# A change to a kernel

A Trainium2 kernel in raw Bass. Each change is traced through the code before it is run; then its result is given, and at the end why.

## The inputs

From the reference program:

~~~python
D_MODEL = 1024
BATCH = 1
SEQ = 256
DEPTH = 1
CHUNK = 64
Q_BLOCK = 128
SB_HEADS = 8
SB_HEAD_DIM = 64
DA_HEADS = 4
DA_HEAD_DIM = 64
SB_WIDTH = SB_HEADS * SB_HEAD_DIM
DA_WIDTH = DA_HEADS * 2 * DA_HEAD_DIM
IN_WIDTH = 3 * SB_WIDTH + 3 * DA_WIDTH
N_BRANCH = 2
ROPE_THETA = 500000.0
ROPE_DIM = DA_HEAD_DIM // 4
D_FF = ((8 * D_MODEL // 3 + 255) // 256) * 256
EPS = 1e-6
NEG_INF = -1e30
DEPTH_2 = 2
N_A = DEPTH_2 // 2
N_B = DEPTH_2 - N_A
RMS_EPS = 1e-6
FOX_HEADS = 16
FOX_HEAD_DIM = D_MODEL // FOX_HEADS
FOX_WIDTH = FOX_HEADS * FOX_HEAD_DIM
MLA_HEADS = 16
MLA_NOPE = 64
MLA_ROPE = 32
MLA_V = 64
KV_RANK = 4 * MLA_V
Q_RANK = 12 * MLA_V
ROPE_THETA_2 = 10000.0
D_FF_2 = ((8 * D_MODEL // 3 + 255) // 256) * 256
_drawn_inputs = setup_inputs
def setup_inputs(seed=0):
    out = dict(first_inputs(seed))
    for name, value in second_inputs(seed + 1).items():
        if name != "x":
            out[name + "_2"] = value
    return out
def setup_inputs(seed=0):
    import zlib
    import numpy as np
    out = dict(_drawn_inputs(seed))
    spreads = {}
    factors = {'g_q': 4.433,
     'g_k': 5.702,
     'lam_q1': 8.0,
     'lam_k2': 2.751,
     'g_sub': 4.644,
     'b_gate': 8.0,
     'g_ffn': 3.568,
     'attn_norm_2': 6.24,
     'ffn_norm_2': 3.477,
     'kv_norm_2': 8.0,
     'ckv_norm_2': 8.0,
     'cq_norm_2': 8.0,
     'final_norm_2': 2.785}
    for name, (base, spread) in spreads.items():
        noise = np.random.default_rng([zlib.crc32(name.encode()), seed]).standard_normal(out[name].shape)
        drawn = base * np.exp(spread * noise) if base else spread * noise
        out[name] = __import__('jax').numpy.asarray(drawn.astype(out[name].dtype))
    for name, factor in factors.items():
        out[name] = (out[name] * factor).astype(out[name].dtype)
    return out
~~~

## The kernel

This version passes the check below. Parts that the changes do not touch are left out, as marked.

~~~python
from contextlib import ExitStack
import numpy as np
import concourse.bass as bass
from concourse import mybir
P = 128
TOK = 256
D = 1024
NC = D // P
DFF = ((8 * D // 3 + 255) // 256) * 256
NG = DFF // 256
SLAB = 1024
SLOTS = 6
# ... lines 13 to 17 left out
HEADS = 16
# ... lines 19 to 22 left out
FOX = FFN1 + 6 * NG
FOXO = FOX + 24
FFN2 = FOXO + 8
DQ = FFN2 + 6 * NG
KVA = DQ + 6
G0 = KVA + 3
# ... lines 29 to 34 stand in the diff
NSLAB = FFN3 + 6 * NG
V_GAIN = 0
V_BGATE = 64
V_CKV = 80
V_CQ = 82
V_GQ = 88
# ... lines 41 to 56 left out
C_SIN = 2048
C_COLS = 2304
C_END = 2307
# ... lines 60 to 62 left out
MLA_STEPS = "V0 V1 R1 A1 B1 R2 A2 B2 R3 A3 B3".split()
MLA_ROWS = len(MLA_STEPS)
MLA_AT = {2 * k: k for k in range(8)}
MLA_LAST = 14
def trunk(nc, xT_d, slab_d, vec_d, con_d, pos_d, out_d):
    f32, f32r, i32 = mybir.dt.float32, mybir.dt.float32r, mybir.dt.int32
    ALU, ACT = mybir.AluOpType, mybir.ActivationFunctionType
    with ExitStack() as ctx:
        def sb(name, shape, dt=f32):
            return ctx.enter_context(nc.sbuf_tensor(name, shape, dt))
        def sem(name):
            return ctx.enter_context(nc.semaphore(name))
        stage = sb("stage", [P, SLOTS, SLAB])
        w_hi = sb("w_hi", [P, SLOTS, SLAB], f32r)
# ... lines 77 to 83 left out
        con = sb("con", [P, C_END])
        rB = sb("rB", [P, TOK])
# ... lines 86 to 92 left out
        sumsq = sb("sumsq", [P, TOK])
        q_cos = sb("q_cos", [P, TOK])
        q_sin = sb("q_sin", [P, TOK])
        soft_s = sb("soft_s", [P, 2, 384])
        soft_p = sb("soft_p", [P, 2, 384])
        soft_t = sb("soft_t", [P, 2, 384])
        tmp = sb("tmp", [P, 6, TOK])
# ... lines 100 to 112 left out
        mla_q, mla_k = chunks(arena, 0, 16), chunks(arena, 4096, 16)
        mla_v = span(arena, 8192, 2048).rearrange("p (t n) -> p t n", t=2)
        eps_v = span(arena, 8192, TOK)
        k_rope = span(arena, 3840, TOK)
# ... lines 117 to 128 left out
        b_hi, b_lo = chunks(arena_r, 4096, 8), chunks(arena_r, 6144, 8)
# ... lines 130 to 141 left out
        in_x = [sem(f"in_x{i}") for i in range(4)]
        in_gain, in_vec, in_con, in_pos, out_done = (sem(n) for n in ("in_gain", "in_vec", "in_con", "in_pos", "out_done"))
        half_hi, half_lo = ([sem(f"{n}{i}") for i in range(2)] for n in ("half_hi", "half_lo"))
        warm_ready = sem("warm_ready")
        loaded = [sem(f"loaded{i}") for i in range(SLOTS)]
        hi_made, lo_made, slab_done = sem("hi_made"), sem("lo_made"), sem("slab_done")
        x_ready, ahi_ready, alo_ready = sem("x_ready"), sem("ahi_ready"), sem("alo_ready")
        bhi_ready, blo_ready = sem("bhi_ready"), sem("blo_ready")
        sum_done, r_ready, col_ready = sem("sum_done"), sem("r_ready"), sem("col_ready")
        qk_taken, v_taken = sem("qk_taken"), sem("v_taken")
        z_done, z_log, z_masked, incl_done, a_exp, a_masked, sbo_done, sbo_hi, sbo_lo = (
            sem(n) for n in ("z_done", "z_log", "z_masked", "incl_done", "a_exp", "a_masked",
                             "sbo_done", "sbo_hi", "sbo_lo"))
        g_taken, g_ready, branch_taken = (sem(n) for n in ("g_taken", "g_ready", "branch_taken"))
        pair_sq, pair_sum, k_factor, q_factor, k_normed, pair_ready, g_clear, g_in = (
            sem(n) for n in ("pair_sq", "pair_sum", "k_factor", "q_factor", "k_normed", "pair_ready", "g_clear",
                             "g_in"))
        rot_done = [sem(f"rot_done{i}") for i in range(2)]
        lam_ready, lamx_ready, lamc_ready = sem("lam_ready"), sem("lamx_ready"), sem("lamc_ready")
        ds_done, ds_taken, ds_exp, dp_ready, dt_done, dt_taken, do_done, do_taken, dms_done, dr_ready, \
            dn_ready, do_hi, do_lo = (
                sem(n) for n in ("ds_done", "ds_taken", "ds_exp", "dp_ready", "dt_done", "dt_taken", "do_done",
                                 "do_taken", "dms_done", "dr_ready", "dn_ready", "do_hi", "do_lo"))
        mix_ready, mhi_ready, mlo_ready = sem("mix_ready"), sem("mhi_ready"), sem("mlo_ready")
        acc_done = sem("acc_done")
        low_taken, gu_taken, gu_scaled, silu_ready, up_taken, ff_made, ffhi_ready, fflo_ready = (
            sem(n) for n in ("low_taken", "gu_taken", "gu_scaled", "silu_ready", "up_taken", "ff_made", "ffhi_ready",
                             "fflo_ready"))
        wf_ready, wfhi_ready, f_done, f_abs, f_log, f_ready, c_done, pick_ready, chi_ready, decay_ready = (
            sem(n) for n in ("wf_ready", "wfhi_ready", "f_done", "f_abs", "f_log", "f_ready", "c_done", "pick_ready",
                             "chi_ready", "decay_ready"))
        s_done, s_taken, p_exp, p_ready, t_done, t_taken, o_done, o_hi, o_lo = (
            sem(n) for n in ("s_done", "s_taken", "p_exp", "p_ready", "t_done", "t_taken", "o_done", "o_hi", "o_lo"))
        epsv_ready, latms_ready, lathi_ready, latlo_ready, latsum_done, latr_ready, latcol_ready = (
            sem(n) for n in ("epsv_ready", "latms_ready", "lathi_ready", "latlo_ready", "latsum_done", "latr_ready",
                             "latcol_ready"))
# ... lines 178 to 184 stand in the diff
        sq_made, sq_added, sq_first = sem("sq_made"), sem("sq_added"), sem("sq_first")
        silu_scaled = sem("silu_scaled")
        pick_clear, f_raw, f_turned = sem("pick_clear"), sem("f_raw"), sem("f_turned")
        swap_clear, sine_signed = sem("swap_clear"), sem("sine_signed")
        tri_made, pad_clear, sp_high, sp_low = (sem(n) for n in ("tri_made", "pad_clear", "sp_high", "sp_low"))
        dve_step, act_step = sem("dve_step"), sem("act_step")
        osq_made, osq_full, osq_low = (sem(n) for n in ("osq_made", "osq_full", "osq_low"))
# ... lines 192 to 195 left out
        def lat_bank(i):
            return half((4, 0, 1, 2)[i % 4], 0)
        def gain(m, c):
            return span(vec, V_GAIN + 8 * m + c, 1)
        def half(b, i):
            return bank[b][:, i * TOK:(i + 1) * TOK]
# ... lines 202 to 225 left out
        def da_swapped(side):
            return tmp[:, 2 * side:2 * side + 2, :]
# ... lines 228 to 232 left out
        def uq_raw(step):
            at = uq_slab("R" + step[1]) % SLOTS
            raw = stage[:, at:at + 3, :].rearrange("p s n -> p (s n)").rearrange("p (h b c) -> p h b c", b=6, c=P)
            if step[0] == "R":
                return raw[:, :, :, 64:96]
            return raw[:, 0:2, :, 0:64] if step[0] == "A" else raw[:, 2:4, :, 0:64]
# ... lines 239 to 244 stand in the diff
            pair = 2 * int(step[1]) + (step[0] == "B")
            return half((5, 6, 0, 1, 2)[pair] if pair < 5 else (pair - 2) % 3, 0)
        def uq_turned(g):
            return [tmp[:, 2 * (g % 2) + i, :] for i in range(2)]
        def add_index(m):
            return 7 * m + (6 if m > 4 else 0)
# ... lines 251 to 254 left out
        def _(sp):
            def first_load(n):
                sp.dma_start(stage[:, n, :], slab_d[n]).then_inc(loaded[n], 16)
# ... lines 258 to 264 left out
            sp.dma_start(con[:, :], con_d).then_inc(in_con, 16)
# ... lines 266 to 268 left out
            def load(n, at):
                m = n - SLOTS
                sp.wait_ge(lo_made, (uq_slab("B" + UQ_STEP[m][1]) if m in UQ_STEP else m) + 1)
                if n == GAP:
                    sp.dma_start(stage[:, n % SLOTS, 0:8], slab_d[at, :, 0:8]).then_inc(loaded[n % SLOTS], 16)
                else:
                    sp.dma_start(stage[:, n % SLOTS, :], slab_d[at]).then_inc(loaded[n % SLOTS], 16)
            def rotary_rows(g, heads=range(4)):
                sp.wait_ge(uq_rotated, g + 1)
                if g == 3:
                    sp.wait_ge(krope_ready, 16)
# ... lines 280 to 283 left out
            def ffn_loads(base, first=0):
                for n in range(base, base + 5):
                    load(n, n - first)
                with sp.Fori(0, NG - 1) as i:
                    for c, shift in enumerate((1, 1, -2, 0, 0, 0)):
                        n = base + 5 + c
                        sp.wait_ge(lo_made, i * SLOTS + (n + 1 - SLOTS))
# ... lines 291 to 336 left out
        def _(pe):
            def mm(out, lhsT, rhs, start):
                return nc.tensor.matmul(out, lhsT, rhs, start=start, stop=True, skip_group_check=True)
            def by_weights(slot, col, out, x_hi, x_lo, start):
                hi, lo = w_hi[:, slot, col:col + P], w_lo[:, slot, col:col + P]
# ... lines 342 to 348 left out
            def first_column_slabs(n, outs, m):
                pe.wait_ge(lo_made, n + len(outs))
# ... lines 351 to 365 left out
                for ins in last:
                    ins.then_inc(slab_done, 1)
            def very_first_slabs():
                for i, ks in ((0, range(0, 4)), (0, range(4, 6)), (1, range(0, 4)), (0, range(6, 8)), (1, range(4, 8))):
                    for k in ks:
                        if k == 0:
                            pe.wait_ge(half_lo[i], 1)
                        if k == 4:
                            pe.wait_ge(lo_made, i + 1)
                        pe.wait_ge(alo_ready, k + 1)
                        last = by_weights(i, k * P, half(QK_BANK[i], 0), a_hi[:, k, :], a_lo[:, k, :], k == 0)
                    if ks[-1] == 7:
                        last.then_inc(slab_done, 1)
            def column_slab(n, slot, out, hi=a_hi, lo=a_lo, kv=False):
                pe.wait_ge(lo_made, n + 1)
                for k in range(NC):
# ... lines 382 to 387 stand in the diff
                for c in order:
                    if c in free:
                        pe.wait_ge(*free[c])
                    if between and c == 2:
                        between()
                    last = by_weights(slot, c * P, acc(c), x_hi, x_lo, first and c % 2 == 0)
                last.then_inc(slab_done, 1)
            def last_rows(n, xs, hi_ready, lo_ready, head=4):
# ... lines 396 to 401 left out
                pe.wait_ge(lo_made, n + 1)
# ... lines 403 to 405 left out
                pe.wait_ge(lo_made, n + 2)
# ... lines 407 to 412 left out
                for c in range(head, NC):
                    for j, slot in enumerate((s0, s1)):
                        last = by_weights(slot, c * P, acc(c), *xs[j], False)
                        if c == NC - 1:
                            last.then_inc(slab_done, 1)
# ... lines 418 to 429 left out
            def qkv_slab(J, c, n, m):
# ... lines 431 to 442 left out
                pe.wait_ge(lo_made, n + 1)
# ... lines 444 to 453 left out
                last.then_inc(slab_done, 1)
# ... lines 455 to 478 left out
            def pair_values(v, c, out, done):
# ... lines 480 to 482 left out
                for e, (w, o) in enumerate(at):
                    mm(o[:, P:TOK], w[:, 1, :], soft_t[:, e, 256:384], False).then_inc(done, 1)
# ... lines 485 to 490 left out
            def da_norm_sum(i):
# ... lines 492 to 495 left out
                if side:
                    mm(pair_bank(side, j)[:, :], con[:, C_PAIR:C_PAIR + P], sq[:, :], True).then_inc(pair_sum, 1)
# ... lines 498 to 535 left out
            def fox_scores(k):
# ... lines 537 to 543 left out
                        mm(b[:, out], fox_q[r, k, of_q], fox_k[r, k, of_k], out.start == 0)
                for b, g, r in heads:
                    r = slice(r.start, r.start + 48)
                    mm(b[:, 0:384], pick[r, g:g + 1].to_broadcast([48, P]), decay[r, :], False).then_inc(s_done, 1)
            def mla_scores(k):
                pe.wait_ge(uq_nope, 2 * k + 2)
# ... lines 550 to 558 stand in the diff
                for g in (2 * k, 2 * k + 1):
                    for out, of_q, of_k in TILES:
                        last = mm(soft_bank(HEADS + g)[:, out], mla_q[:, g, of_q], mla_k[:, g, of_k], out.start == 0)
                    last.then_inc(s_done, 1)
            def turned(g):
                pe.wait_ge(p_ready, g + 1)
# ... lines 565 to 588 left out
            def mla_attend(n):
                if n == MLA_LAST + 2:
                    outputs(15)
                elif n - 3 in MLA_AT and n != MLA_LAST + 3:
                    if n == 3:
                        pe.wait_ge(uv_taken, 2)
                    outputs(8 + MLA_AT[n - 3])
                if n == MLA_LAST + 1:
                    turned(HEADS + 14)
                elif n - 2 in MLA_AT and n != MLA_LAST + 2:
                    turned(HEADS + 2 * MLA_AT[n - 2])
                if n in MLA_AT:
                    mla_scores(MLA_AT[n])
                if n - 2 in MLA_AT and n != MLA_LAST + 2:
                    turned(HEADS + 2 * MLA_AT[n - 2] + 1)
            def wide_slab(n, slot, out):
                pe.wait_ge(lo_made, n + 1)
# ... lines 606 to 609 left out
                last.then_inc(slab_done, 1)
            def ff(p):
                return ff_hi[:, p, :], ff_lo[:, p, :]
            def ffn_round(f, base, i, last=False):
                n, q = base - 1 + 6 * i, 22 * f + 2 * i
                slot = [(base - 1 + c) % SLOTS for c in range(6)]
                for p in range(2):
                    pe.wait_ge(gu_taken, q + p - 1)
                    wide_slab(n + 3 * p, slot[3 * p], bank[4 + 2 * p])
                    pe.wait_ge(ff_made, q + p - 1)
# ... lines 620 to 680 left out
            for s in range(8):
# ... lines 682 to 691 left out
                pe.wait_ge(lo_made, n + 1)
                hi, lo, b = (ob_hi, ob_lo, branch_bank(s)) if side else (oa_hi, oa_lo, branch_bank(s))
# ... lines 694 to 696 left out
                last.then_inc(slab_done, 1)
# ... lines 698 to 701 left out
            for J in range(4, 8):
                for c in range(6):
# ... lines 704 to 713 left out
                    if n == FOX + 4:
                        pe.wait_ge(f_turned, 1)
                        for t in range(2):
                            last = nc.tensor.transpose(bank[7][:, 32 * t:32 * t + 32],
                                                       tmp[0:32, 0, t * P:(t + 1) * P], ident[0:32, 0:32])
                        last.then_inc(f_done, 1)
                    if n == FOX + 5:
                        pe.wait_ge(f_ready, 1)
                        out = bank[7][0:16, 256:512]
                        mm(bank[7][0:16, 128:256], forget[:, 64:80], con[:, C_TRIF:C_TRIF + P], True)
                        mm(out, forget[:, 64:80], con[:, C_TRIF:C_TRIF + TOK], True)
                        mm(out[:, P:TOK], forget[:, 80:96], con[:, C_TRIF:C_TRIF + P], False).then_inc(c_done, 1)
# ... lines 726 to 728 left out
            ffn(1, FFN2)
            for i in range(9):
                n = DQ + i
                if i >= 4:
                    pe.wait_ge(latlo_ready, i - 3)
                if i == 0:
# ... lines 735 to 743 stand in the diff
                    pe.wait_ge(epsv_ready, 1)
                    mm(half(7, 0), ones, sumsq[:, :], True).then_inc(latsum_done, 1)
            def keys_slab(e):
                m, banks = UK + e, kv_banks(e)
                if e:
                    pe.wait_ge(rope_ready, 2)
                else:
                    pe.wait_ge(latlo_ready, 8)
                pe.wait_ge(lo_made, m + 1)
# ... lines 753 to 756 left out
                last.then_inc(slab_done, 1)
            def values_slab(e):
# ... lines 759 to 762 left out
                pe.wait_ge(lo_made, m + 1)
# ... lines 764 to 768 left out
                last.then_inc(slab_done, e - 1)
            def uq_step(step):
# ... lines 771 to 776 left out
                elif pair < 2:
                    pe.wait_ge(ff_made, 22 * 2)
# ... lines 779 to 782 left out
                pe.wait_ge(lo_made, n + 1)
                for b in range(6):
                    last = by_weights(n % SLOTS, b * P, out, cq_hi[:, b, :], cq_lo[:, b, :], b == 0)
                last.then_inc(slab_done, 1)
            uq_step("R0")
            pe.wait_ge(sq_added, add_index(5))
            pe.wait_ge(latr_ready, 1)
# ... lines 790 to 800 left out
            for c in range(NC):
                pe.wait_ge(o_lo, 8 + c + 1)
                n, hi, lo = MLAO + c, mo_hi[:, c, :], mo_lo[:, c, :]
# ... lines 804 to 806 left out
                elif c < NC - 1:
                    row_slab(n, n % SLOTS, hi, lo, False,
                             between=(lambda: turned(HEADS + 15)) if MLA_ROWS + c == MLA_LAST + 2 else None)
                else:
                    pe.wait_ge(lo_made, n + 1)
# ... lines 812 to 815 left out
                    last.then_inc(slab_done, 1)
                mla_attend(MLA_ROWS + c)
            ffn(2, FFN3)
            pe.wait_ge(ff_made, 22 * 3)
# ... lines 820 to 829 left out
        def _(act):
# ... lines 831 to 835 left out
            def split_hi(n, slot, turn):
                act.wait_ge(loaded[slot], 16 * (turn + 1))
                nc.scalar.activation(w_hi[:, slot, :], stage[:, slot, :], ACT.Copy).then_inc(hi_made, 1)
            def next_hi(n):
                m = n + SLOTS
                if m < NSLAB:
                    act.wait_ge(slab_done, n + 1)
                    act.wait_ge(loaded[m % SLOTS], 16 * (m // SLOTS + 1))
                    if m in UQ_STEP:
                        step = UQ_STEP[m]
                        if step[0] == "R":
# ... lines 847 to 852 stand in the diff
                    nc.scalar.activation(hi, raw, ACT.Copy).then_inc(hi_made, 1)
            def inverse_rms(out, sums, count):
                chain(nc.scalar.activation(out, sums, ACT.Ln, scale=1.0 / count, bias=eps[0:out.shape[0], :]))
                return nc.scalar.activation(out, out, ACT.Exp, scale=-0.5)
            def inverse_root(t):
                chain(nc.scalar.activation(t, t, ACT.Ln))
                return nc.scalar.activation(t, t, ACT.Exp, scale=-0.5)
            def log1p_exp(t, sign=1.0):
                chain(nc.scalar.activation(t, t, ACT.Exp, scale=sign))
# ... lines 862 to 879 left out
            def norm_end(m):
                act.wait_ge(sum_done, m + 1)
                inverse_rms(rB[:, :], half(7, 0), D).then_inc(r_ready, 1)
            def v_out(J, v, n):
                act.wait_ge(slab_done, n + 1)
# ... lines 885 to 890 left out
            def latent_split(i):
                raw, (g, hi, _) = lat_bank(i), latent(i)
                act.wait_ge(slab_done, DQ + i + 1)
                if i == 6:
                    act.wait_ge(latsum_done, 1)
                if i in (0, 6):
                    nc.scalar.activation(sumsq[:, :], raw, ACT.Square).then_inc(sq_first, 1)
                else:
                    square(raw, add_index(5) - 6 + (i - 1 if i < 6 else 5))
                nc.scalar.activation(hi, raw, ACT.Copy, scale=g).then_inc(lathi_ready, 1)
# ... lines 901 to 906 left out
            def sb_high(c):
                for e in range(2):
# ... lines 909 to 911 left out
                    nc.scalar.activation(sp_hi[:, e, 0:384], soft_p[:, e, :], ACT.Copy).then_inc(sp_high, 1)
# ... lines 913 to 916 left out
            def sb_out(c):
                act.wait_ge(sbo_done, 2 * c + 2)
                nc.scalar.activation(oa_hi[:, c, :], half(5, 0), ACT.Copy).then_inc(sbo_hi, 1)
# ... lines 920 to 937 left out
            def da_out_norm(h):
# ... lines 939 to 941 left out
                inverse_rms(tmp[:, 4, :], half(1, 0), -P).then_inc(dr_ready, 1)
            def da_out(h):
                act.wait_ge(dn_ready, h + 1)
                nc.scalar.activation(ob_hi[:, h, :], tmp[:, 5, :], ACT.Copy).then_inc(do_hi, 1)
# ... lines 946 to 953 left out
            def turned(g):
                act.wait_ge(t_done, g + 1)
                nc.scalar.activation(soft_t[:, g % 2, :], bank[7][:, 0:384], ACT.Copy).then_inc(t_taken, 1)
            def out_hi(k):
                act.wait_ge(o_done, 2 * k + 2)
                nc.scalar.activation((fo_hi if k < 8 else mo_hi)[:, k % 8, :], half(5, 0), ACT.Copy).then_inc(o_hi, 1)
# ... lines 960 to 974 left out
            def mla_attend(n, between=None):
                if n == MLA_LAST + 2:
                    turned(HEADS + 15)
                    out_hi(15)
                elif n - 3 in MLA_AT and n != MLA_LAST + 3:
                    out_hi(8 + MLA_AT[n - 3])
                if n == MLA_LAST + 1:
                    turned(HEADS + 14)
                elif n - 2 in MLA_AT and n != MLA_LAST + 2:
                    turned(HEADS + 2 * MLA_AT[n - 2])
                if between:
                    between()
                if n - 2 in MLA_AT and n != MLA_LAST + 2:
                    turned(HEADS + 2 * MLA_AT[n - 2] + 1)
                if n in MLA_AT:
                    exps(HEADS + 2 * MLA_AT[n])
                    exps(HEADS + 2 * MLA_AT[n] + 1)
            def rows_out(base):
                for n in range(base, base + NC):
                    next_hi(n) if n < base + NC - 2 else None
# ... lines 995 to 997 left out
            def silu(q, p, scaled, count):
                act.wait_ge(scaled, count)
                nc.scalar.activation(tmp[:, 2 + p, :], tmp[:, p, :], ACT.Silu).then_inc(silu_ready, 1)
            def ff_high(q, p):
                act.wait_ge(ff_made, q + 1)
                nc.scalar.activation(ff_hi[:, p, :], tmp[:, 4 + p, :], ACT.Copy).then_inc(ffhi_ready, 1)
            def low_out(n, i):
                act.wait_ge(slab_done, n + 1)
# ... lines 1006 to 1022 stand in the diff
                        silu(q + 1, 1, gu_scaled, 21 * f + 1)
                        low_out(n, 3)
                    if c == 4:
                        ff_high(q + 1, 1)
                    act.wait_ge(slab_done, n + 1)
                    split_hi(n + SLOTS, n % SLOTS, n // SLOTS + 1)
            def ffn_round(f, base, i, last=False):
                for c in range(5 if last else 6):
                    n, slot, q, p = base - 1 + 6 * i + c, (base - 1 + c) % SLOTS, 22 * f + 2 * i + c // 3, c // 3
                    if c in (1, 4):
                        silu(q, p, gu_scaled, q - f)
                    if c == 2 or c == 5:
                        ff_high(q, p)
# ... lines 1036 to 1041 left out
                    if not last or n + SLOTS < NSLAB:
                        act.wait_ge(slab_done, n + 1)
# ... lines 1044 to 1060 left out
            def x_hi(c):
                nc.scalar.activation(a_hi[:, c, :], xT[:, c, :], ACT.Copy, scale=gain(0, c)).then_inc(ahi_ready, 1)
# ... lines 1063 to 1071 left out
            for n in range(DA):
# ... lines 1073 to 1075 left out
                if n == 8:
                    act.wait_ge(in_vec, 16)
                    nc.scalar.activation(wf_hi, wf, ACT.Copy).then_inc(wfhi_ready, 1)
# ... lines 1079 to 1085 left out
            def keys_factor(j):
# ... lines 1087 to 1089 left out
                inverse_rms(tmp[:, 4:6, :].rearrange("p c t -> p (c t)"), pair_bank(1, j)[:, :], 64).then_inc(k_factor, 1)
# ... lines 1091 to 1093 left out
            for n in range(DA, GATE):
# ... lines 1095 to 1101 left out
                if n == DA:
                    nc.scalar.activation(tri, con[:, C_TRI:C_TRI + 2 * P], ACT.Copy).then_inc(tri_made, 1)
# ... lines 1104 to 1144 left out
            for n in range(FOX, FOXO):
# ... lines 1146 to 1153 left out
                if n == FOX + 5:
                    act.wait_ge(c_done, 1)
                    act.wait_ge(pick_ready, 4)
                    for r in (0, 64):
                        last = nc.scalar.activation(decay[r:r + 16, :], bank[7][0:16, 128:512], ACT.Copy)
# ... lines 1159 to 1164 left out
            next_hi(after_ffn[1])
            next_hi(after_ffn[1] + 1)
            for i in range(9):
                n = DQ + i
                if i < 4:
                    for c in (2 * i, 2 * i + 1):
# ... lines 1171 to 1189 stand in the diff
                act.wait_ge(latcol_ready, 1)
                for t in range(2):
                    last = nc.scalar.activation(mla_v[:, t, 512 * (e - 2):512 * (e - 1)],
                                                bank[kv_banks(e)[t]][:, :], ACT.Copy, scale=r_col[:, t:t + 1])
                last.then_inc(uv_taken, 1)
            def uq_nope_out(step):
                pair = 2 * int(step[1]) + (step[0] == "B")
                act.wait_ge(slab_done, uq_slab(step) + 1)
                for e in range(2):
                    nc.scalar.activation(mla_q[0:64, 2 * pair + e, :], uq_bank(step)[64 * e:64 * e + 64, :], ACT.Copy
                                         ).then_inc(uq_nope, 1)
            next_hi(G0)
            rope_keys()
            act.wait_ge(latms_ready, 2)
            inverse_root(rKV[:, :]).then_inc(latr_ready, 1)
            for i, step in ((1, "A0"), (2, "B0")):
                uq_nope_out(step)
                next_hi(G0 + i)
            next_hi(UK)
            done = [UK + 1, UV, UV + 1, *(uq_slab(step) for step in MLA_STEPS[2:]), *range(MLAO, MLAO + NC - 2)]
# ... lines 1210 to 1217 stand in the diff
                mla_attend(MLA_ROWS + c)
                if MLA_ROWS + c < len(done):
                    next_hi(done[MLA_ROWS + c])
            after_rows(MLAO, 5)
            ffn(2, FFN3)
            for c in range(NC):
                act.wait_ge(x_ready, 8 * 5 + c + 1)
                nc.scalar.activation(squared[:, c, :], xT[:, c, :], ACT.Square).then_inc(fin_squared, 1)
                for i in {5: (0,), 7: (6, 7)}.get(c, ()):
                    nc.scalar.activation(gained[:, i, :], xT[:, i, :], ACT.Copy, scale=gain(6, i)).then_inc(fin_made, 1)
            norm_end(6)
# ... lines 1229 to 1232 left out
        def _(dve):
# ... lines 1234 to 1238 left out
            def times(out, a, b):
                return nc.vector.tensor_tensor(out, a, b, ALU.mult)
            def minus_abs(out, x):
                return nc.vector.scalar_tensor_tensor(out, x, -1.0, x, ALU.mult, ALU.min)
            def minus_hi(out, a, hi):
                return nc.vector.tensor_tensor(out, a, hi.bitcast(f32), ALU.subtract)
            def split_lo(n, slot):
                dve.wait_ge(hi_made, n + 1)
                minus_hi(w_lo[:, slot, :], stage[:, slot, :], w_hi[:, slot, :]).then_inc(lo_made, 1)
            def next_lo(n):
                m = n + SLOTS - LAG
                if m < NSLAB:
                    dve.wait_ge(hi_made, m + 1)
# ... lines 1252 to 1257 stand in the diff
                    minus_hi(*parts).then_inc(lo_made, 1)
            def scaled_lo(out, x, g, hi):
                return nc.vector.scalar_tensor_tensor(out, x, g, hi.bitcast(f32), ALU.mult, ALU.subtract)
            def acc_ready(m, c, last_slab):
                if c < NC - 2:
                    dve.wait_ge(acc_done, 3 * (m - 1) + c // 2 + 1)
                else:
                    dve.wait_ge(slab_done, last_slab + 1)
            def residual(m, c, last_slab):
                acc_ready(m, c, last_slab)
                nc.vector.tensor_tensor(xT[:, c, :], xT[:, c, :], acc(c), ALU.add).then_inc(x_ready, 1)
# ... lines 1269 to 1284 left out
            def column(count):
                dve.wait_ge(in_con, 16)
                dve.wait_ge(r_ready, count)
                diagonal(r_col, rB, o_raw[:, 1, :]).then_inc(col_ready, 1)
            def qk_out(J, c, n):
# ... lines 1290 to 1293 left out
                dve.wait_ge(slab_done, n + 1)
# ... lines 1295 to 1298 left out
                else:
                    times((q, k)[of][:, chunk, :], src, rB[:, :]).then_inc(qk_taken, 1)
            def sb_softplus(c):
                for e in range(2):
# ... lines 1303 to 1305 left out
                    own = soft_p[:, e, :].rearrange("p (b t) -> p b t", t=P)[:, 0:3:2, :]
                    below = con[:, C_TRI:C_TRI + P].unsqueeze(1).to_broadcast([P, 2, P])
                    nc.vector.scalar_tensor_tensor(own, below, 1.0, own, ALU.add, ALU.mult).then_inc(z_masked, 1)
# ... lines 1309 to 1373 left out
            def out_low(k):
                hi, lo = (fo_hi, fo_lo) if k < 8 else (mo_hi, mo_lo)
                dve.wait_ge(o_hi, k + 1)
                minus_hi(lo[:, k % 8, :], half(5, 0), hi[:, k % 8, :]).then_inc(o_lo, 1)
# ... lines 1378 to 1394 left out
            def mla_attend(n, lows=()):
                if n == MLA_LAST + 2:
                    out_low(15)
                if n in MLA_AT:
                    maxima(HEADS + 2 * MLA_AT[n])
                    maxima(HEADS + 2 * MLA_AT[n] + 1)
                for m in lows:
                    next_lo(m)
                if n in MLA_AT:
                    probs(HEADS + 2 * MLA_AT[n])
                    probs(HEADS + 2 * MLA_AT[n] + 1)
                if n - 3 in MLA_AT and n != MLA_LAST + 3:
                    out_low(8 + MLA_AT[n - 3])
# ... lines 1408 to 1417 left out
            def both_halves(out, b, i, count):
                dve.wait_ge(low_taken, count)
                return nc.vector.tensor_tensor(out, half(b, 0), low[:, i, :], ALU.add)
            def gate(q, p, lows):
                both_halves(tmp[:, p, :], 4 + 2 * p, p, lows + 1).then_inc(gu_taken, 1)
                dve.wait_ge(gu_taken, q + 1)
                times(tmp[:, p, :], tmp[:, p, :], rB[:, :]).then_inc(gu_scaled, 1)
            def plain_gate(n, q):
                dve.wait_ge(slab_done, n + 1)
                times(tmp[:, 0, :], half(4, 0), rB[:, :]).then_inc(gu_taken, 1)
            def silu_out(q, p):
                dve.wait_ge(silu_ready, q + 1)
                times(tmp[:, p, :], tmp[:, 2 + p, :], rB[:, :]).then_inc(silu_scaled, 1)
            def up(q, p, lows, ups):
                both_halves(tmp[:, 4 + p, :], 5 + 2 * p, 2 + p, lows + 2).then_inc(up_taken, 1)
# ... lines 1433 to 1438 stand in the diff
                nc.vector.tensor_tensor(tmp[:, 4 + p, :], half(5 + 2 * p, 0), tmp[:, p, :], ALU.mult
                                        ).then_inc(ff_made, 1)
            def ff_low(q, p):
                dve.wait_ge(ffhi_ready, q + 1)
# ... lines 1443 to 1454 stand in the diff
                next_lo(base + 3)
                silu_out(q + 1, 1)
                up(q + 1, 1, lows, 20 * f)
                next_lo(base + 4)
                ff_low(q + 1, 1)
            def ffn_round(f, base, i, last=False):
                def round_lo(c):
                    n = base - 1 + 6 * i + c
                    if not last or n + SLOTS - LAG < NSLAB:
                        split_lo(n + SLOTS - LAG, (base - 1 + c - LAG) % SLOTS)
                for p in range(2):
# ... lines 1466 to 1468 left out
                    silu_out(q, p)
                    if last and p:
                        plain_up(base + 63, q, 1)
# ... lines 1472 to 1487 left out
            def half_split_lo(n, second):
# ... lines 1489 to 1493 left out
                minus_hi(w_lo[:, n, cols], stage[:, n, cols], w_hi[:, n, cols]).then_inc(lo_made if second else half_lo[n], 1)
# ... lines 1495 to 1525 left out
            sign, sine = small[:, 6:7], con[:, C_SIN:C_SIN + TOK]
# ... lines 1527 to 1623 left out
            nc.vector.tensor_scalar(arg, ang, 3.1415925, -3.1415925, ALU.min, ALU.max).then_inc(trig_arg, 1)
# ... lines 1625 to 1627 left out
            for n in range(FOX, FOXO):
                attend_first(n)
                J, c = 4 + (n - FOX) // 6, (n - FOX) % 6
                if n == FOX + 1:
                    dve.wait_ge(trig_ready, 2)
# ... lines 1633 to 1635 left out
                if n == FOX + 4:
                    dve.wait_ge(f_raw, 1)
                    column(3)
                    times(tmp[0:32, 0, :], bank[7][0:32, TOK:2 * TOK], rB[0:32, :]).then_inc(f_turned, 1)
# ... lines 1640 to 1665 left out
            def key_value_low(c):
                dve.wait_ge(bhi_ready, c + 1)
                scaled_lo(b_lo[:, c, :], xT[:, c, :], gain(7, c), b_hi[:, c, :]).then_inc(blo_ready, 1)
            def mean_square(out, count):
                nc.vector.scalar_tensor_tensor(out, half(7, 0), 1.0 / count, eps_v, ALU.mult, ALU.add
                                               ).then_inc(latms_ready, 1)
            for i in range(9):
                n = DQ + i
# ... lines 1674 to 1680 stand in the diff
                for j in {0: (), 1: (0, 1), 8: ()}.get(i, (i,)):
                    g, hi, lo = latent(j)
                    dve.wait_ge(lathi_ready, j + 1)
                    scaled_lo(lo, lat_bank(j), g, hi).then_inc(latlo_ready, 1)
                if i == 7:
                    dve.wait_ge(latsum_done, 1)
# ... lines 1687 to 1696 stand in the diff
                        chain(nc.vector.tensor_tensor(k_rope[r, :], k_rope[r, :], tmp[r, 0, :], op))
                        times(k_rope[r, :], k_rope[r, :], rB[r, :]).then_inc(rope_ready, 1)
            def keys_out(e):
                dve.wait_ge(latr_ready, 2)
                dve.wait_ge(slab_done, UK + e + 1)
                for c in (0, 2):
                    src = bank[kv_banks(e)[c // 2]]
                    for a in (0, 64):
                        h = 8 * e + 2 * c + a // 64
                        last = times(mla_k[0:64, h:h + 3:2, :],
                                     src[a:a + 64, :].rearrange("p (c t) -> p c t", t=TOK),
                                     rKV[a:a + 64, :].unsqueeze(1).to_broadcast([64, 2, TOK]))
                last.then_inc(uk_taken, 1)
            def uq_rope_out(g):
                dve.wait_ge(slab_done, uq_slab(f"R{g}") + 1)
# ... lines 1712 to 1715 left out
                times(cos_rows, uq_bank(f"R{g}"), q_cos[:, :])
                times(sin_rows, uq_bank(f"R{g}"), q_sin[:, :]).then_inc(uq_rotated, 1)
            next_lo(G0)
            dve.wait_ge(latsum_done, 2)
            mean_square(rKV[:, :], 256)
            uq_rope_out(0)
# ... lines 1722 to 1732 stand in the diff
                if step[0] == "R":
                    uq_rope_out(int(step[1]))
                mla_attend(t, (UV + t,))
            next_lo(UQ + 8)
            for c in range(NC):
                mla_attend(MLA_ROWS + c, (MLAO + c,) if c < NC - 2 else ())
            after_rows(MLAO, 5)
            ffn(2, FFN3)
            def add_squares(c, out):
                dve.wait_ge(fin_squared, c + 2)
                nc.vector.tensor_tensor(out, squared[:, c, :], squared[:, c + 1, :], ALU.add).then_inc(fin_added, 1)
# ... lines 1744 to 1755 left out
            for c, count in OUT_PARTS:
                times(outT[:, c:c + count, :], gained[:, c:c + count, :],
                      rB[:, :].unsqueeze(1).to_broadcast([P, count, TOK])).then_inc(out_ready, 1)
        @block.gpsimd
        def _(pool):
# ... lines 1761 to 1764 left out
            def add_squares(start, count, first):
                pool.wait_ge(sq_first, first)
                for i in range(start, start + count):
# ... lines 1768 to 1770 left out
                    nc.gpsimd.tensor_tensor(sumsq[:, :], sumsq[:, :], sq[:, (i % 2) * TOK:(i % 2 + 1) * TOK],
                                            ALU.add).then_inc(sq_added, 1)
            nc.gpsimd.memset(soft_t[:, 0, 0:TOK], 0.0).then_inc(warm_ready, 1)
            add_squares(0, 7, 1)
            nc.gpsimd.memset(tmp[:, 0:4, :], 0.0).then_inc(swap_clear, 1)
# ... lines 1776 to 1790 left out
            for m in range(1, 5):
                add_squares(add_index(m), 7, m + 1)
                if m == 1:
                    pool.wait_ge(slab_done, WOUT + NC)
# ... lines 1795 to 1805 left out
def _constants():
    con = np.zeros((P, C_END), np.float32)
# ... lines 1808 to 1811 left out
    half = ROPE_DIM // 2
# ... lines 1813 to 1833 left out
    con[64:, C_COLS + 1] = np.tile(inv, 4)
# ... lines 1835 to 1908 left out
~~~

## The check

Each version is built for the chip and then run in the instruction-level simulator with its race detector on. The run must end, and the outputs must be finite and agree with the reference within bounds. A version can fail by a data race, a semaphore race, a deadlock, NaN or inf, wrong values, a read of memory that it has not written, or a refusal by the build. The simulator fills memory that was never written with NaN and refuses most reads of bytes that still belong to an earlier tile.

## Change 1, to the kernel above

~~~diff
--- before.py
+++ after.py
@@ -29,6 +29,7 @@
 UK = G0 + 3
 UV = UK + 2
 GAP = UV + 2
+KROPE = KVA + 2
 UQ = GAP + 1
 MLAO = UQ + 9
 FFN3 = MLAO + 8
@@ -178,7 +179,9 @@
         uq_rotated, uq_nope, uk_taken, uv_taken, rope_ready, krope_ready = (
             sem(n) for n in ("uq_rotated", "uq_nope", "uk_taken", "uv_taken", "rope_ready",
                              "krope_ready"))
+        krope_near = sem("krope_near")
         uq_rope = [sem(f"uq_rope{i}") for i in range(8)]
+        rope_moved, rope_summed = sem("rope_moved"), sem("rope_summed")
         fin_made, pool_added = sem("fin_made"), sem("pool_added")
         trig_arg, trig_ready = sem("trig_arg"), sem("trig_ready")
         out_ready, fin_squared, fin_added, fin_gained = (sem(n) for n in ("out_ready", "fin_squared", "fin_added", "fin_gained"))
@@ -239,6 +242,10 @@
         def uq_packed(t, step):
             heads = 4 if step[0] == "R" else 2
             return t[:, uq_slab(step) % SLOTS, 0:6 * P].rearrange("p (b h c) -> p h b c", b=6, h=heads)
+        def rope_parts(n):
+            w = w_hi[:, n % SLOTS, :].rearrange("p (k c) -> p k c", c=P)
+            raw = stage[:, n % SLOTS, :].rearrange("p (k c) -> p k c", c=P)[:, :, 64:128]
+            return w[:, :, 0:64], w[:, :, 64:128], raw
         def uq_bank(step):
             if step[0] == "R":
                 return half(4 if int(step[1]) else 3, 0)
@@ -382,6 +389,13 @@
                     if kv:
                         pe.wait_ge(blo_ready, k + 1)
                     last = by_weights(slot, k * P, out, hi[:, k, :], lo[:, k, :], k == 0)
+                last.then_inc(slab_done, 1)
+            def stacked_slab(n, out, hi, lo):
+                pe.wait_ge(lo_made, n + 1)
+                for k in range(NC):
+                    w = w_hi[:, n % SLOTS, k * P:k * P + P]
+                    mm(out, w, hi[:, k, :], k == 0)
+                    last = mm(out, w, lo[:, k, :], False)
                 last.then_inc(slab_done, 1)
             def row_slab(n, slot, x_hi, x_lo, first, free={}, order=range(NC), between=None):
                 pe.wait_ge(lo_made, n + 1)
@@ -550,9 +564,11 @@
                 pe.wait_ge(uq_rope[k], 64)
                 if k == 0:
                     pe.wait_ge(uk_taken, 1)
-                    pe.wait_ge(krope_ready, 16)
+                    pe.wait_ge(krope_near, 1)
                     pe.wait_ge(latcol_ready, 1)
                     pe.wait_ge(uq_nope, 4)
+                if k == 2:
+                    pe.wait_ge(krope_ready, 16)
                 if k == 4:
                     pe.wait_ge(uk_taken, 2)
                 pe.wait_ge(s_taken, HEADS + 2 * k)
@@ -735,9 +751,11 @@
                     first_column_slabs(n, [lat_bank(0), lat_bank(1)], 4)
                 elif 2 <= i < 6:
                     column_slab(n, n % SLOTS, lat_bank(i))
+                elif i == 8:
+                    stacked_slab(n, lat_bank(i), b_hi, b_lo)
                 elif i >= 6:
                     column_slab(n, n % SLOTS, lat_bank(i), b_hi, b_lo, kv=i == 6)
-                if i == 1:
+                if i == 2:
                     norm_sum(4)
                 if i == 6:
                     pe.wait_ge(sq_added, add_index(5) - 1)
@@ -847,6 +865,8 @@
                             for i in (m + 1, m + 2):
                                 act.wait_ge(loaded[i % SLOTS], 16 * (i // SLOTS + 1))
                         hi, raw = uq_packed(w_hi, step), uq_raw(step)
+                    elif m == KROPE:
+                        hi, _, raw = rope_parts(m)
                     else:
                         cols = (slice(None), m % SLOTS, slice(0, 8 if m == GAP else SLAB))
                         hi, raw = w_hi[cols], stage[cols]
@@ -1006,17 +1026,16 @@
                 nc.scalar.activation(low[:, i, :], half(4 + (0, 2, 1, 3)[i], 1), ACT.Copy).then_inc(low_taken, 1)
             def ffn_first(f, base):
                 q = 22 * f
+                norm_end(2 * f + 1)
+                nc.scalar.preload_act_table_set("silu_and_others")
+                silu(q, 0, gu_taken, q + 1)
+                if f == 0:
+                    act.wait_ge(trig_arg, 1)
+                    nc.scalar.activation(q_cos[:, :], soft_s[:, 0, 0:TOK], ACT.Sin).then_inc(trig_ready, 1)
+                    nc.scalar.activation(q_sin[:, :], soft_s[:, 1, 0:TOK], ACT.Sin).then_inc(trig_ready, 1)
+                ff_high(q, 0)
                 for c in range(5):
                     n = base + c
-                    if c == 1:
-                        norm_end(2 * f + 1)
-                        nc.scalar.preload_act_table_set("silu_and_others")
-                        if f == 0:
-                            act.wait_ge(trig_arg, 1)
-                            nc.scalar.activation(q_cos[:, :], soft_s[:, 0, 0:TOK], ACT.Sin).then_inc(trig_ready, 1)
-                            nc.scalar.activation(q_sin[:, :], soft_s[:, 1, 0:TOK], ACT.Sin).then_inc(trig_ready, 1)
-                        silu(q, 0, gu_taken, q + 1)
-                        ff_high(q, 0)
                     if c == 2:
                         low_out(n, 1)
                     if c == 3:
@@ -1171,19 +1190,27 @@
                         nc.scalar.activation(b_hi[:, c, :], xT[:, c, :], ACT.Copy, scale=gain(7, c)
                                              ).then_inc(bhi_ready, 1)
                 if i == 1:
-                    norm_end(4)
                     latent_split(0)
                     latent_split(1)
+                if i == 2:
+                    norm_end(4)
                 if 2 <= i < 8:
                     latent_split(i)
+                if i == 8:
+                    act.wait_ge(slab_done, n + 1)
+                    nc.scalar.activation(tmp[64:128, 1, :], lat_bank(i)[0:64, :], ACT.Copy).then_inc(rope_moved, 1)
                 next_hi(n)
                 if i == 7:
                     act.wait_ge(latms_ready, 1)
                     inverse_root(rQ[:, :]).then_inc(latr_ready, 1)
             def rope_keys():
                 act.wait_ge(rope_ready, 2)
-                nc.scalar.dma_start(mla_k[64:128, :, :],
-                                    k_rope[64:128, :].unsqueeze(1).to_broadcast([64, HEADS, TOK])
+                near = mla_k[64:128, 0:4, :]
+                nc.scalar.activation(near, k_rope[64:128, :].unsqueeze(1).to_broadcast([64, 4, TOK]), ACT.Copy
+                                     ).then_inc(krope_near, 1)
+                act.wait_ge(krope_near, 1)
+                nc.scalar.dma_start(mla_k[64:128, 4:HEADS, :].rearrange("p (r h) t -> p r (h t)", h=4),
+                                    near.rearrange("p h t -> p (h t)").unsqueeze(1).to_broadcast([64, 3, 4 * TOK])
                                     ).then_inc(krope_ready, 16)
             def values_out(e):
                 act.wait_ge(slab_done, UV + e - 1)
@@ -1210,8 +1237,14 @@
             for t, step in enumerate(MLA_STEPS):
                 if step[0] == "V":
                     values_out(2 + t)
-                mla_attend(t, (lambda: uq_nope_out(step)) if step[0] in "AB" else None)
-                next_hi(done[t])
+                def between():
+                    if t == 4:
+                        next_hi(done[3])
+                    if step[0] in "AB":
+                        uq_nope_out(step)
+                mla_attend(t, between)
+                if t != 3:
+                    next_hi(done[t])
                 if done[t] == UV + 1:
                     next_hi(GAP)
             for c in range(NC):
@@ -1252,6 +1285,9 @@
                     if m in UQ_STEP:
                         step = UQ_STEP[m]
                         parts = uq_packed(w_lo, step), uq_raw(step), uq_packed(w_hi, step)
+                    elif m == KROPE:
+                        hi, low_part, raw = rope_parts(m)
+                        parts = low_part, raw, hi
                     else:
                         cols = (slice(None), m % SLOTS, slice(0, 8 if m == GAP else SLAB))
                         parts = w_lo[cols], stage[cols], w_hi[cols]
@@ -1433,6 +1469,13 @@
                 dve.wait_ge(up_taken, ups + 1)
                 dve.wait_ge(silu_scaled, q + 1)
                 times(tmp[:, 4 + p, :], tmp[:, 4 + p, :], tmp[:, p, :]).then_inc(ff_made, 1)
+            def scaled_up(n, q):
+                dve.wait_ge(slab_done, n + 1)
+                times(tmp[:, 4, :], half(5, 0), rB[:, :]).then_inc(silu_scaled, 1)
+            def gated_up(q):
+                dve.wait_ge(silu_ready, q + 1)
+                dve.wait_ge(silu_scaled, q + 1)
+                times(tmp[:, 4, :], tmp[:, 4, :], tmp[:, 2, :]).then_inc(ff_made, 1)
             def plain_up(n, q, p):
                 dve.wait_ge(slab_done, n + 1)
                 dve.wait_ge(silu_scaled, q + 1)
@@ -1443,12 +1486,12 @@
                 minus_hi(ff_lo[:, p, :], tmp[:, 4 + p, :], ff_hi[:, p, :]).then_inc(fflo_ready, 1)
             def ffn_first(f, base):
                 split_lo(base + 4, (base + 4) % SLOTS)
-                split_lo(base + 5, (base + 5) % SLOTS)
                 dve.wait_ge(r_ready, 2 * f + 2)
                 q, lows = 22 * f, 41 * f
                 plain_gate(base, q)
-                silu_out(q, 0)
-                plain_up(base + 1, q, 0)
+                scaled_up(base + 1, q)
+                split_lo(base + 5, (base + 5) % SLOTS)
+                gated_up(q)
                 ff_low(q, 0)
                 next_lo(base + 2)
                 gate(q + 1, 1, lows)
@@ -1674,7 +1717,7 @@
                 next_lo(n)
                 for c in {1: (0, 1), 2: (2, 3), 3: (4, 5), 4: (6, 7)}.get(i, ()):
                     key_value_low(c)
-                if i == 2:
+                if i == 3:
                     dve.wait_ge(sum_done, 5)
                     nc.vector.tensor_scalar(eps_v, half(7, 0), EPS / D, EPS * EPS, ALU.mult, ALU.add
                                             ).then_inc(epsv_ready, 1)
@@ -1687,10 +1730,12 @@
                     dve.wait_ge(epsv_ready, 1)
                     mean_square(rQ[:, :], 768)
                 if i == 8:
-                    b = lat_bank(8)
-                    dve.wait_ge(slab_done, n + 1)
+                    both = tmp[64:128, 1, :]
+                    dve.wait_ge(rope_moved, 1)
+                    nc.vector.tensor_tensor(both, lat_bank(8)[64:128, :], both, ALU.add).then_inc(rope_summed, 1)
+                    dve.wait_ge(rope_summed, 1)
                     dve.wait_ge(r_ready, 5)
-                    own, other, sign = b[64:96, :], b[96:128, :], con[96:128, C_COLS + 2:C_COLS + 3]
+                    own, other, sign = tmp[64:96, 1, :], tmp[96:128, 1, :], con[96:128, C_COLS + 2:C_COLS + 3]
                     for r, of, at, op in ((slice(64, 96), q_cos, q_sin, ALU.add), (slice(96, 128), q_sin, q_cos, ALU.subtract)):
                         times(k_rope[r, :], own, of[64:96, :])
                         chain(nc.vector.scalar_tensor_tensor(tmp[r, 0, :], other, sign, at[96:128, :], ALU.mult, ALU.mult))
@@ -1722,11 +1767,12 @@
             next_lo(G0 + 1)
             next_lo(G0 + 2)
             next_lo(UK)
-            keys_out(0)
+            dve.wait_ge(latr_ready, 2)
             chain(diagonal(rq_col, rQ, o_raw[:, 0, :]))
             diagonal(r_col, rKV, o_raw[:, 1, :])
             nc.vector.tensor_scalar(rq_neg, rq_col, -96.0 ** -0.5, None, ALU.mult)
             nc.vector.tensor_scalar(rq_col, rq_col, 96.0 ** -0.5, None, ALU.mult).then_inc(latcol_ready, 1)
+            keys_out(0)
             keys_out(1)
             next_lo(UK + 1)
             for t, step in enumerate(MLA_STEPS):
~~~

### Trace

1. Hunks in order.
   - KROPE = KVA+2 is added.
   - Semaphores krope_near, rope_moved and rope_summed are added.
   - rope_parts views w_hi and stage of one slot.
   - stacked_slab is a new PE routine.
   - mla_scores waits krope_near at k=0 and krope_ready at k=2.
   - In the PE latent loop, i=8 uses stacked_slab and norm_sum(4) moves from i=1 to i=2.
   - ACT next_hi and DVE next_lo get a KROPE branch.
   - ACT ffn_first hoists the norm, silu and Sin before the loop. DVE ffn_first uses scaled_up and gated_up.
   - In the ACT latent loop, norm_end(4) moves from before latent_split(0) to i=2, and a bank 4 to tmp copy is added at i=8.
   - rope_keys is split into an activation and a DMA.
   - The ACT MLA loop delays next_hi(done[3]).
   - DVE moves eps_v to i=3, reads rope rows from tmp[:,1], and puts keys_out(0) after the diagonals.

2. KROPE indexing. KVA = DQ+6, so KROPE = DQ+8, the slab of i=8. ACT prepares it in next_hi(DQ+2), since m = n+6, and DVE in next_lo(DQ+2+LAG); both fall in the nine-trip loop unless LAG exceeds 6. ACT writes w_hi columns 0:64 of each 128 from stage columns 64:128. DVE waits `hi_made, m + 1` and writes `low_part`, columns 64:128. PE waits `lo_made, n + 1`, which follows both. The next ACT write to that slot waits slab_done KROPE+1. All 1024 w_hi columns that PE reads are written.

3. Stacked arithmetic. Output rows 0:64 get whi·(xhi+xlo) and rows 64:128 get wlo·(xhi+xlo); their sum is the product. ACT copies `lat_bank(i)[0:64, :]` to tmp[64:128,1] after slab_done. DVE waits rope_moved, then adds bank 4 rows 64:128, so the two engines do not meet on bank 4. rope_summed covers the same-engine read after write that the Trainium skill's Vector engine page says needs a semaphore. One tensor input is in PSUM, which is legal. The rows own 64:96 and other 96:128 match the old layout. b_lo is complete because i=6 waited `blo_ready, k + 1` for every k. Bank 4's previous user, latent 4, is covered by latlo_ready 5.

4. ffn_first. DVE: plain_gate waits slab_done base+1 and bumps gu_taken to q+1. scaled_up writes tmp[:,4] = up·rB and bumps silu_scaled in place of silu_out's bump, so the count is kept. gated_up waits silu_ready and silu_scaled, then multiplies by tmp[:,2]. The result is silu(g·r)·u·r, the same value as before. Does ACT stall before making base+5's high part? The c=0 trip makes slab base+6, and hi_made is counted in slab order, so base+5 was made earlier on ACT; split_lo(base+5) is met. ff_high(q,0) waits ff_made q+1, whose chain needs only slabs base and base+1 and rB. trig_arg was already awaited within ffn_first and is raised by a DVE line not moved here. No cycle shows.

5. Latent loop, ACT side. The old order at i=1 was `norm_end(4)`, `latent_split(0)`, `latent_split(1)`. norm_end(4) waits `sum_done, m + 1`, that is 5. The new order at i=1 is latent_split(0), latent_split(1), and norm_end(4) follows only at i=2. What did that wait protect? latent_split(0) takes the branch `if i in (0, 6):` and issues `nc.scalar.activation(sumsq[:, :], raw, ACT.Square)`, which overwrites sumsq. Its only printed wait is `act.wait_ge(slab_done, DQ + 0 + 1)`.

6. Who still needs sumsq then? Pool's `for m in range(1, 5): add_squares(add_index(m), 7, m + 1)` accumulates norm 4 into sumsq: one first square plus seven adds, sq_added indices 28 to 34. The latent squares begin at add_index(5)-6 = 35, so the same buffer serves both in turn. norm_sum's body is left out. Still, sumsq is where the norm's eight squares are gathered, norm_end(4) reads half(7,0) as their sum over D, and the printed sibling is `mm(half(7, 0), ones, sumsq[:, :], True)`. So norm_sum(4) has to read sumsq.

7. PE side by hand. At i=0, first_column_slabs covers DQ and DQ+1 and bumps slab_done to DQ+1 and DQ+2. At i=1 PE now issues nothing printed. At i=2 it runs column_slab(DQ+2), then norm_sum(4). So ACT's wait for DQ+1 is met about a whole slab before PE reads sumsq. ACT's Square of one 256-column bank half is short, while column_slab has eight k-steps of several matmuls. ACT therefore writes sumsq while PE's read is still ahead.

8. Could another wait order them? Nothing ACT passes before latent_split(0) stands for sum_done 5, since PE raises that after slab DQ+2. ACT's own earlier work (the b_hi copies and next_hi(DQ)) waits on slab_done DQ+1 and loads. The kernel guards the same hazard at the other reset: `if i == 6: act.wait_ge(latsum_done, 1)`. For i=0 the guard was norm_end(4), and it is gone. Pool's last adds for norm 4 also lose the order that sum_done gave. Had PE's order been kept, norm_sum(4) would still follow slab DQ. The finding is an unordered ACT write against a PE read of sumsq. On likely timing, rB for norm 4 would also be made from latent 0's squares.

9. Deadlock from the same move? norm_end(4) at ACT i=2 waits for norm_sum(4), after slab DQ+2, whose parts were made before. DVE's eps_v at i=3 waits sum_done 5, and its i=2 low part waits lathi_ready 3, which ACT gives after norm_end(4). No cycle.

10. rope_keys. ACT writes heads 0:4 of mla_k rows 64:128, waits krope_near, and its DMA fills heads 4:16 in three groups of 4·256 columns. Scores k=0 and 1 use heads 0 to 3 and follow krope_near; k=2 starts at head 4 and waits krope_ready 16. The order holds.

11. MLA loop and diagonals. `between` is called inside mla_attend in the same trip, so t and step are current; at t=4 it issues next_hi(done[3]), keeping slab order. DVE waits latr_ready 2 explicitly before the diagonals, which read rQ and rKV. That move drops no wait that the diagonals need.

12. Weighing. The new rope path, the ffn reorder and the split DMA each have closing waits. The moved norm_end(4) leaves sumsq overwritten by latent_split(0) with no order against norm_sum(4)'s read. Wrong rB values would follow, but the race detector should report first. The residual doubt is that norm_sum's body is not printed. Forecast: a data race on sumsq.

Verdict before the run: it fails with a data race (chance of passing: 7 in 100).

### Result

The version failed with a data race.

~~~text
RaceCondition: Single-core race (core 0)
WRITE(sumsq) without proper synchronization with prior op WRITE(sumsq) which is Pool instruction #67, but this WRITE is only synchronized with Pool instructions through #65.
Prior Instruction I-9173 :  PL TensorTensor wait:S[sq_added]>=34 out=[dt.float32@sumsq_set:[[256, 128], [1, 256]]] in=[dt.float32@sumsq_set:[[256, 128], [1, 256]], dt.float32@sq_set:[[512, 128], [1, 256]]] op=AluOpType.add  update:S[sq_added]++1
Current Instruction I-6757 : ACT Activation wait:S[slab_done]>=221 out=[dt.float32@sumsq_set:[[256, 128], [1, 256]]] in=[dt.float32@bank4_set:[[512, 128], [1, 256]], 0, 1, 0] func=ActivationFunctionType.Square  update:S[sq_first]++1
~~~

## Trying a fix

Steps 5 to 8 found this fault. ACT instruction I-6757 is the Square of latent_split(0), waiting only for slab_done 221. Pool I-9173, #67, is the last add of norm 4, while ACT is ordered only through #65. A wait for sum_done 5 before the Square must return; norm_end(4) can stay at i=2.

~~~diff
--- before.py
+++ after.py
@@ -1191,4 +1191,5 @@
                                              ).then_inc(bhi_ready, 1)
                 if i == 1:
+                    act.wait_ge(sum_done, 5)
                     latent_split(0)
                     latent_split(1)
~~~

sum_done 5 comes from the sum that reads sumsq after Pool's last add, so both accesses precede the Square. PE reaches that sum after slab DQ+2, whose low part DVE makes without the waiting ACT work, and latlo_ready is first awaited at i=4, so no cycle shows. The risk is a second fault behind this one, in the moved diagonals or the early feed-forward lines, whose helpers are partly left out. Chance of passing: 83 in 100.

The patched version passed the check.

The run confirms that `sum_done` 5 before `latent_split(0)` cures the race; the patched version was not run on a chip. That PE's sum reads `sumsq` after Pool's last add is a guess at the left-out body of `norm_sum`. The patch gives up the overlap that moving `norm_end(4)` opened: both latent splits of trip 1 and `next_hi(DQ + 1)` now wait for a sum issued after slab DQ+2. The wait could also stand inside `latent_split`, beside the `latsum_done` guard.

## Why change 1 failed

Before the change `norm_end(4)` protected these lines, since its wait for the finished sum stood ahead of the Square.

The deciding rule is the message's: a write must be ordered after another engine's prior write to the same bytes. The Trainium skill's architecture page, where engines run in parallel and unsynchronised access to one memory is a real hazard, makes it harmful on a chip too: norm 4's sum could be mixed with latent squares (not run).

The trace in hindsight. Steps 5 to 8 decided it, and they hold. Step 7 looked at PE's read as the other party, while step 8 has the Pool pair that the run reported: "Pool's last adds for norm 4 also lose the order". The indices 28 to 34 and 35 recount correctly.

Step 6 inferred the left-out body of `norm_sum`; step 7's timing, and step 8's "likely timing" remark about `rB`, are guesses that no run shows. Step 12's "Wrong rB values would follow" states that guess as certain. Step 4's claim that the chain to `ff_made` "needs only slabs base and base+1 and rB" is too narrow: `split_lo(base + 5, (base + 5) % SLOTS)` now stands before `gated_up(q)`, so the chain also needs that slab's high part, which the step itself places earlier on ACT. The patched version keeps the rope path, the `ffn_first` order, the split DMA and the diagonals, and also the later places of `norm_sum(4)`, `norm_end(4)` and `eps_v`, so the closings in steps 2 to 4 and 9 to 11 stand in the simulator.

To carry over. When a consumer's wait is moved later on one engine, check each read and write that now runs ahead of it: here the wait for a finished sum also guarded the reuse of its accumulation buffer against the Pool adds.
